# A change to a kernel

A Trainium2 kernel in raw Bass. Each change is traced through the code before it is run; then its result is given, and at the end why.

## The inputs

From the reference program:

~~~python
D_MODEL = 1024
BATCH = 1
SEQ = 256
DEPTH = 2
BLOCK = 128
EPS = 1e-6
NEG = -1e30
MLA_HEADS = 8
MLA_Q_RANK = 256
MLA_KV_RANK = 128
MLA_NOPE = 64
MLA_ROPE = 32
MLA_V = 64
MLA_WIDTH = MLA_HEADS * MLA_V
ROPE_THETA = 10000.0
SWA_HEADS = 8
SWA_KV_HEADS = 2
SWA_GROUP = SWA_HEADS // SWA_KV_HEADS
SWA_HEAD_DIM = 64
SWA_WINDOW = 128
SWA_WIDTH = SWA_HEADS * SWA_HEAD_DIM
SWA_KV_WIDTH = SWA_KV_HEADS * SWA_HEAD_DIM
DIFF_HEADS = 4
DIFF_HEAD_DIM = 64
DIFF_WIDTH = DIFF_HEADS * 2 * DIFF_HEAD_DIM
REL_BUCKETS = 32
REL_MAX_DIST = 128
REL_HEADS = SWA_HEADS + DIFF_HEADS
N_BRANCH = 3
IN_SPLITS = (MLA_Q_RANK, MLA_KV_RANK, MLA_ROPE, MLA_WIDTH,
             SWA_WIDTH, SWA_KV_WIDTH, SWA_KV_WIDTH, SWA_WIDTH,
             DIFF_WIDTH, DIFF_WIDTH, DIFF_WIDTH, DIFF_WIDTH,
             N_BRANCH * D_MODEL)
IN_COLS = sum(IN_SPLITS)
N_EVEN = (DEPTH + 1) // 2
N_ODD = DEPTH // 2
LRU_WIDTH = D_MODEL // 2
LRU_BLOCKS = 8
LRU_BLOCK = LRU_WIDTH // LRU_BLOCKS
TOP_K = 2
def setup_inputs(seed=0):
    out = dict(first_inputs(seed))
    for name, value in second_inputs(seed + 1).items():
        if name != "x":
            out[name + "_2"] = value
    return out
def setup_inputs(seed=0):
    import zlib
    import numpy as np
    out = dict(_drawn_inputs(seed))
    spreads = {}
    factors = {'g_q': 4.65,
     'sink': 8.0,
     'norm_mix_2': 2.936,
     'norm_ffn_2': 2.77,
     'norm_final_2': 8.11,
     'ev_ga_b_2': 8.0,
     'ev_gx_b_2': 8.0,
     'ev_f_b_2': 15.131,
     'od_gate_b_2': 5.156,
     'od_head_norm_2': 4.667}
    for name, (base, spread) in spreads.items():
        noise = np.random.default_rng([zlib.crc32(name.encode()), seed]).standard_normal(out[name].shape)
        drawn = base * np.exp(spread * noise) if base else spread * noise
        out[name] = __import__('jax').numpy.asarray(drawn.astype(out[name].dtype))
    for name, factor in factors.items():
        out[name] = (out[name] * factor).astype(out[name].dtype)
    return out
~~~

## The kernel

This version passes the check below. Parts that the changes do not touch are left out, as marked.

~~~python
from contextlib import ExitStack
import numpy as np
import concourse.bass as bass
from concourse import mybir
F32 = mybir.dt.float32
F32R = mybir.dt.float32r
I32 = mybir.dt.int32
U32 = mybir.dt.uint32
ALU = mybir.AluOpType
ACT = mybir.ActivationFunctionType
AX_X = mybir.AxisListType.X
P = 128
# ... lines 13 to 47 left out
    before = (j < i)
# ... lines 49 to 56 left out
    def tick(self, sem, *step, by=1):
        self.counts[sem.name] = self.counts.get(sem.name, 0) + by
        self.counts[(sem.name, *step)] = self.counts[sem.name]
        return by
    def when(self, sem, *step):
        return self.known.get((sem.name, *step), 1)
def two_blocks(nc, A, C, out, known):
    _, S, D = A["x"].shape
    L = A["w_in"].shape[0]
    KD, NT = D // P, S // P
    FF = A["ev_ffn_w1_2"].shape[2]
    NE, _, FE = A["od_exp_w1_2"].shape[1:]
    SLOT, RING = 2048, 6
    ticks = Ticks(known)
    tick, when = ticks.tick, ticks.when
# ... lines 72 to 82 left out
    def sem(name):
        return ctx.enter_context(nc.semaphore(name))
# ... lines 85 to 138 left out
    probs = split(sq_flat, 4, NT, S)
# ... lines 140 to 166 left out
    before, iota = mean[256], mean[128]
# ... lines 168 to 235 left out
        rows.append((dst, ap, n, vec_at[name] + n))
    for name in ("g_pre", "g_post", "b_ada", "norm_mix_2", "norm_ffn_2"):
        vector_rows(name, A[name].rearrange("l (c p) -> (l c) p", p=P), A[name].shape[0] * A[name].shape[1] // P, rowsA)
    vector_rows("norm_final_2", A["norm_final_2"].rearrange("(c p) -> c p", p=P), KD, rowsA)
    NA = rows[-1][3]
    for name in ("g_q", "g_kv", "g_sub", "ev_conv_b_2", "ev_ga_b_2", "ev_gx_b_2", "ev_lambda_2", "od_gate_b_2",
                 "od_head_norm_2"):
        vector_rows(name, A[name].rearrange("l (c p) -> (l c) p", p=P), A[name].shape[0] * A[name].shape[1] // P, rowsB)
    vector_rows("ev_conv_w_2", A["ev_conv_w_2"].rearrange("l t (c p) -> (l t c) p", p=P), 16, rowsB)
    NB = rows[-1][3] - NA
    def vec(name, i, n=1):
        a = vec_at[name] + i
        return vecs[:, a:a + n]
    cursor = [0]
    def few(n):
        cursor[0] += n
        assert cursor[0] <= 512
        return small[:, cursor[0] - n:cursor[0]]
    c_act, c_t = few(8), few(8)
    modsum, mod, gain, gpost = few(24), few(24), few(8), few(8)
    sink = few(L * 8)
    rel_bias_sb = few(12)[0:32, :]
    iota8 = few(8)
    lamv, lamp, lame = split(few(4 * L), 4, L), few(2 * L), few(2 * L)
    nlam, gsub = few(L), few(L)
    mx, nmx, den, rden, esink, scl = (split(few(8), 4, 2) for _ in range(6))
    fb, eps, group_head = few(1), few(1), few(1)
    halfb, nsp = few(8), few(4)
    lru_s, lru_p = few(4), few(4)
    KINDS, ROOM = (False, True, False, False, True, False), P // 2
    assert not KINDS[-1]
    AHEAD = len(KINDS)
    MAXI, SHARES = NE + 5, 3
    assert 2 * S < 4 * (P + 1)
    route = split(few(16 * 8), 16, 8)
    item_pos, item_gate = split(few(NT * (MAXI + 1)), NT, MAXI + 1), split(few(NT * (MAXI + 1)), NT, MAXI + 1)
    item_expert, item_count = few(MAXI + 1), few(1)
    slot_gate = few(1)
    second_id = few(MAXI - NE)
    rtok = few(8)
    ssum = few(2)
    expert_pos, expert_gate = split(few(NT * NE), NT, NE), split(few(NT * NE), NT, NE)
    tokens_of, room, item_order = few(8), few(8), few(8)
    loaded_rows, loaded_bias, loaded_tables = sem("loaded_rows"), sem("loaded_bias"), sem("loaded_tables")
    loaded_block2 = sem("loaded_block2")
    loaded_gla, loaded_moe = sem("loaded_gla"), sem("loaded_moe")
    x_in, ident_in = sem("x_in"), sem("ident_in")
    lines_out, table_in = sem("lines_out"), sem("table_in")
    slot_loaded = [sem(f"slot_loaded{i}") for i in range(RING)]
    consts_set, rows_ready = sem("consts_set"), sem("rows_ready")
    psum_ready = sem("psum_ready")
    act_step, dve_step, ada_step = sem("act_step"), sem("dve_step"), sem("ada_step")
    weighted_step = sem("weighted_step")
    x_ready, h_ready, sq_ready, rstd_ready = sem("x_ready"), sem("h_ready"), sem("sq_ready"), sem("rstd_ready")
    upper_ready, lower_ready = sem("upper_ready"), sem("lower_ready")
    h_upper_ready, h_split = sem("h_upper_ready"), sem("h_split")
    left_hi_ready, left_ready = sem("left_hi_ready"), sem("left_ready")
    piece_hi_ready, piece_ready = sem("piece_hi_ready"), sem("piece_ready")
    lame_ready, root_ready = sem("lame_ready"), sem("root_ready")
# ... lines 295 to 301 stand in the diff
    stat_ready, probT_ready, o_ready = sem("stat_ready"), sem("probT_ready"), sem("o_ready")
    oc_ready, y_ready, yo_ready = sem("oc_ready"), sem("y_ready"), sem("yo_ready")
    o_upper_ready, o_split = sem("o_upper_ready"), sem("o_split")
    lru_act, lru_dve, lru_pool = sem("lru_act"), sem("lru_dve"), sem("lru_pool")
    flog_spread, clog_sum, clog_rows = sem("flog_spread"), sem("clog_sum"), sem("clog_rows")
    clog_ready, hidden_ready, silu_ready = sem("clog_ready"), sem("hidden_ready"), sem("silu_ready")
    gla_act, gla_dve, gstate_ready = sem("gla_act"), sem("gla_dve"), sem("gstate_ready")
    gscore_ready, go_ready = sem("gscore_ready"), sem("go_ready")
    route_ready, route_act = sem("route_ready"), sem("route_act")
    tok_ready, loaded_norm = sem("tok_ready"), sem("loaded_norm")
    pos_ready = sem("pos_ready")
    item_products, item_scalar, item_vector = sem("item_products"), sem("item_scalar"), sem("item_vector")
    expert_loaded = [sem(f"expert_loaded{i}") for i in range(ERING)]
    own_scalar, own_products, own_vector = sem("own_scalar"), sem("own_products"), sem("own_vector")
    last_scalar, last_products, last_vector = sem("last_scalar"), sem("last_products"), sem("last_vector")
    stored = sem("stored")
    stream = []
    where = {}
    loaded_at = []
    def item(key, src, shape=None, copies=None):
        n = len(stream)
        where[key] = n
        shape = shape or tuple(src.shape[1:])
        assert int(np.prod(shape)) <= SLOT
        at = (n % RING) * SLOT
        tile = split(ring[:, at:at + int(np.prod(shape))], *shape)
        copies = copies(tile) if copies else [(tile, src)]
        stream.append((tile, copies))
        loaded_at.append((loaded_at[n - RING] if n >= RING else 0) + 16 * len(copies))
    def cols(name, l, a, b, k=None):
        w = A[name][l]
        return w.rearrange("(k p) n -> p k n", p=P)[:, :, a:b]
    ADA_FIRST, ADA_BEHIND = (0, 2, 1), 3
    ADA_ROWS = ADA_FIRST + (ADA_BEHIND,)
    ADA_LATER = {("ukv", 0): (0, 4), ("zb1", 0): (0, 5), ("qc1", 0): (1, 0)}
    ADA_SPREAD = {("gcols", 0, 0): (1, 2), ("gcols", 0, 3): (1, 3), ("gcols", 0, 5): (1, 1),
                  ("gcols", 1, 0): (1, 4), ("gcols", 1, 3): (1, 5)}
    ADA_UNITS = [u for _, u in ADA_LATER.items()]
    ADA_SLOW = [u for _, u in ADA_SPREAD.items()]
    def ada_tiles(lu, i):
        for j in (2 * i, 2 * i + 1):
            item(("ada", lu, j), cols("w_ada", lu, 256 * j, 256 * j + 256))
    def ada_halves(i):
        w = A["w_ada"][0].rearrange("(a k p) n -> a p k n", a=2, p=P)
        for a in range(2):
            item(("ada", 0, 2 * i + a), w[a][:, :, 512 * i:512 * i + 512])
    def ada_items(key, l):
        if (key, l) in ADA_LATER:
            ada_tiles(*ADA_LATER[key, l])
    for l in range(L):
        if l == 0:
            for i in ADA_FIRST:
                ada_halves(i)
        edges = [("cq", 0, 256), ("ckv", 256, 416), ("za", 416, 672), ("za1", 672, 928), ("qb", 928, 1440),
                 ("kvb", 1440, 1696), ("zb", 1696, 2208), ("qc", 2208, 2464),
                 ("qc1", 2464, 2720), ("kc", 2720, 2976), ("kc1", 2976, 3232), ("vc", 3232, 3488),
                 ("vc1", 3488, 3744), ("zc", 3744, 4000), ("zc1", 4000, 4256)]
        for key, a, b in edges:
            if key in ("qb", "zb"):
# ... lines 361 to 480 left out
    unit_no = {u[:3]: n for n, u in enumerate([u for l in range(L) for u in units(l)])}
    turned = [u[:3] for l in range(L) for u in units(l) if u[3]]
    turn_no = {u: n for n, u in enumerate(turned)}
    SCALE = {"a": float(HEAD + ROPE) ** -0.5, "b": HEAD ** -0.5, "c": HEAD ** -0.5, "f": HEAD ** -0.5}
# ... lines 485 to 561 left out
    def _(pe):
# ... lines 563 to 587 left out
        def mean_square(key, n, scale, tile=sq, first=0, halfway=lambda: None):
            b = claim("gemm", ("ms", *key), rstd_ready, *key)
            for k in range(n):
                pe.wait_ge(sq_ready, when(sq_ready, *key, k))
                m = nc.tensor.matmul(b[:, 0:S], mean[scale], tile[:, first + k], start=(k == 0), stop=(k == n - 1))
# ... lines 593 to 595 left out
        def token_square(b, at, tile, k, scale, start, stop):
            for t in range(NT):
                m = nc.tensor.matmul(b[:, at + t:at + t + 1], tile[:, k, P * t:P * t + P], mean[scale][:, 0:1],
# ... lines 599 to 613 left out
        def keep_busy(n):
            b = order["attn"][turn["attn"] % 4]
            pe.wait_ge(*busy[b])
            for _ in range(n):
# ... lines 618 to 630 left out
        def project(*targets, fresh=None):
# ... lines 632 to 636 left out
            for k in range(KD):
                if fresh:
                    pe.wait_ge(h_split, when(h_split, *fresh, k))
                for b, (hi, lo), (key, _, (tile, j)) in zip(banks, weights, targets):
# ... lines 641 to 696 left out
                if k % 4 == 0:
                    w = take("ada", 0, 2 * i + k // 4)
                group = slice(32 * (k % 4), 32 * (k % 4) + 32)
                m = nc.tensor.matmul(b[group], c_act[:, k:k + 1].broadcast_to([P, 32]), w[:, k % 4],
                                     start=k < 4, stop=k >= 4, skip_group_check=True)
            m.then_inc(psum_ready, wrote("modrow", i))
            for a in range(2):
                release("ada", 0, 2 * i + a)
        def turn_modulation(i):
            b = claim("attn", ("mod", 0, i), modsum_ready, 0, i)
            pe.wait_ge(modrow_ready, when(modrow_ready, i))
            for j in range(4):
                m = nc.tensor.matmul(b[:, j:j + 1], ada_rows[:, ADA_ROWS.index(i) % 2, P * j:P * j + P], group_head,
                                     start=True, stop=True)
            m.then_inc(psum_ready, wrote("mod", 0, i))
        def turn_vectors():
            pe.wait_ge(loaded_rows, when(loaded_rows, "all"))
            b = claim("gemm", ("vecs",), vecs_ready, "all")
            nc.tensor.transpose(b[:, 0:NA], rowsA[0:NA, :], ident[0:NA, 0:NA])
            m = nc.tensor.transpose(b[:, NA:NA + NB], rowsB[0:NB, :], ident[0:NB, 0:NB])
            m.then_inc(psum_ready, wrote("vecs"))
        pe.wait_ge(ident_in, when(ident_in, "all"))
        pe.wait_ge(c_in, when(c_in, "c"))
        b = claim("gemm", ("c",), vecs_ready, "c_act")
        nc.tensor.transpose(b[:, 0:KD], c_rows, ident[0:KD, 0:KD]).then_inc(psum_ready, wrote("c"))
        pe.wait_ge(x_in, when(x_in, "x"))
        for t in range(NT):
            for g in range(2):
                b = claim("gemm", ("xT", t, g), x_ready, "in", t, g)
                for c in range(4):
                    m = nc.tensor.transpose(b[:, P * c:P * c + P], xin[:, t, (4 * g + c) * P:(4 * g + c) * P + P], ident)
                m.then_inc(psum_ready, wrote("xT", t, g))
        pe.wait_ge(vecs_ready, when(vecs_ready, "c_act"))
        modulation_rows(ADA_ROWS[0])
        pe.wait_ge(consts_set, when(consts_set, "mean"))
        mean_square(("pre", 0), KD, 1024, halfway=turn_vectors)
        pe.wait_ge(consts_set, when(consts_set, "head"))
        def scores(u):
            br, l, i, _ = u
            b = claim("attn", ("s", br, l, i), exp_ready, "exp", br, l, i)
            pe.wait_ge(rope_ready, when(rope_ready, "q", l, i))
            pe.wait_ge(proj_ready, when(proj_ready, "kn", l, 3))
            pe.wait_ge(proj_ready, when(proj_ready, "krows", l))
            for t in range(NT):
                m = nc.tensor.matmul(b[:, S * t:S * t + S], q_full(i)[0:HEAD + ROPE, P * t:P * t + P], k_full(i)[0:HEAD + ROPE],
                                     start=True, stop=True)
            m.then_inc(psum_ready, wrote("s", br, l, i))
        def pair_scores(*pair):
            banks = [claim("attn", ("s", br, l, i), scored, br, l, i) for br, l, i, _ in pair]
            br, l = pair[0][0:2]
            pe.wait_ge(proj_ready, when(proj_ready, "kb" if br == "b" else "kc", l, 0 if br == "b" else 3))
            for t in range(NT):
                for half, (b, (_, _, i, _)) in enumerate(zip(banks, pair)):
                    r, tok = slice(HEAD * half, HEAD * half + HEAD), slice(P * t, P * t + P)
                    q, k = (qb[r, i % 4, tok], kb[r]) if br == "b" else (qc[r, i // 2, tok], kc[r, i // 2])
                    m = nc.tensor.matmul(b[:, S * t:S * t + S], q, k, start=True, stop=True)
                    if t == NT - 1:
                        m.then_inc(psum_ready, wrote("s", br, l, i))
        def turn_probs(u):
            br, l, i, _ = u
            b = claim("attn", ("t", br, l, i), probT_ready, br, l, i)
            pe.wait_ge(prob_ready, when(prob_ready, br, l, i))
            p = probs[:, unit_no[br, l, i] % 4]
            for t in range(NT):
                for k in range(NT):
                    m = nc.tensor.transpose(b[:, S * k + P * t:S * k + P * t + P], p[:, t, P * k:P * k + P], ident)
            m.then_inc(psum_ready, wrote("t", br, l, i))
        def values(u):
            br, l, i, _ = u
            b = claim("attn", ("o", br, l, i), oc_ready, "sq", l, i // 2)
            pe.wait_ge(probT_ready, when(probT_ready, br, l, i))
            pe.wait_ge(proj_ready, when(proj_ready, "vc", l, 1))
            pT = probsT[:, turn_no[br, l, i] % 2]
            for k in range(NT):
                m = nc.tensor.matmul(b[:, 0:S], vc[:, k, P * (i // 2):P * (i // 2) + P], pT[:, k],
                                     start=(k == 0), stop=(k == NT - 1))
            m.then_inc(psum_ready, wrote("o", br, l, i))
        def pair_values(u, w):
            br, l, i, _ = w
            b = claim("attn", ("o", br, l, i), o_ready, br, l, i)
            pe.wait_ge(probT_ready, when(probT_ready, br, l, i))
            pe.wait_ge(proj_ready, when(proj_ready, *(("va", l, 1) if br == "a" else ("vb", l))))
            for k in range(NT):
                for half, (_, _, j, _) in enumerate((u, w)):
                    at = HEAD * (j if br == "a" else half)
                    m = nc.tensor.matmul(b[HEAD * half:HEAD * half + HEAD, 0:S], (va if br == "a" else vb)[:, k, at:at + HEAD],
                                         probsT[:, turn_no[br, l, j] % 2, k], start=(k == 0), stop=(k == NT - 1),
                                         skip_group_check=True)
            m.then_inc(psum_ready, wrote("o", br, l, i))
        def run_units(us, between, behind):
            for n in range(len(us) + 2):
                if n < len(us):
                    if us[n][0] == "a":
                        scores(us[n])
                    elif n % 2 == 0:
                        pair_scores(us[n], us[n + 1])
                    between(n)
                else:
                    behind(n - len(us))
                if n > 2 and n % 2 and us[n - 2][0] != "c":
                    pair_values(us[n - 3], us[n - 2])
                if 0 < n <= len(us) and us[n - 1][3]:
                    turn_probs(us[n - 1])
                if n > 1 and us[n - 2][0] == "c" and us[n - 2][3]:
                    values(us[n - 2])
        wo_slot = {}
        def branch_out(br, l, c):
            if br != "c":
                tile, j = ("wo" + br, l, c // 4), c // 2 % 2
                n, col = first[tile] + j, slice(P * (c % 2), P * (c % 2) + P)
                if c == 0:
                    pe.wait_ge(o_split, when(o_split, br, l))
                if c % 2 == 0:
                    pe.wait_ge(lower_ready, when(lower_ready, n))
                b = claim("gemm", ("wo" + br, l, c), y_ready, br, l, c)
                hi, lo = upper_tile(n), upper_source(n)[1]
                for k in range(4):
                    m = product(b[:, 0:S], (hi[:, k, col], lo[:, k, col]), [o_[:, k] for o_ in o_parts(br)], k == 0, k == 3)
                m.then_inc(psum_ready, wrote("wo" + br, l, c))
                if c % 2:
                    upper_used[n] = ticks.counts["psum_ready"]
                if c % 4 == 3:
                    release(*tile)
# ... lines 820 to 978 left out
        def fox_turn(i):
            b = claim("gemm", ("t", "f", i), probT_ready, "f", i)
            pe.wait_ge(prob_ready, when(prob_ready, "f", i))
            p = probs[:, i % 4].rearrange("p a b -> p (a b)")
# ... lines 983 to 1447 left out
    def _(act):
# ... lines 1449 to 1457 left out
        nc.scalar.activation(c_t, b[:, 0:KD], ACT.Tanh, scale=0.5).then_inc(act_step, tick(act_step, "c"))
        def modulation(l, i):
# ... lines 1460 to 1462 left out
            nc.scalar.activation(modsum[:, 4 * i:4 * i + 4], b[:, 0:4], ACT.Copy)\
                .then_inc(modsum_ready, tick(modsum_ready, l, i))
        def modulation_row(i):
# ... lines 1466 to 1469 left out
            nc.scalar.activation(ada_rows[:, n % 2], b, ACT.Copy).then_inc(modrow_ready, tick(modrow_ready, i))
# ... lines 1471 to 1483 left out
        def piece_upper(n):
            if n >= len(pieces):
                return
            i = where[pieces[n][0]]
            act.wait_ge(slot_loaded[i % RING], loaded_at[i])
            if n >= PIECES:
                act.wait_ge(psum_ready, piece_used[n - PIECES])
            src = piece_source(n)
            nc.scalar.activation(piece_tiles(n, *src.shape[1:])[0], src, ACT.Copy)\
                .then_inc(piece_hi_ready, tick(piece_hi_ready, n))
        def form_upper(n):
            if n >= len(uppers):
                return
            i = where[uppers[n][0]]
            act.wait_ge(slot_loaded[i % RING], loaded_at[i])
            if n >= PIECES:
                act.wait_ge(psum_ready, upper_used[n - PIECES])
            nc.scalar.activation(upper_tile(n), upper_source(n)[0], ACT.Copy)\
                .then_inc(upper_ready, tick(upper_ready, n))
        def form_behind(tile, j):
            form_upper(first[tile] + j + PIECES)
        def left_upper(key, k, src, *ready, into=left_hi):
            act.wait_ge(*ready)
            nc.scalar.activation(into[:, k], src, ACT.Copy).then_inc(left_hi_ready, tick(left_hi_ready, *key, k))
        def row_root(*key, slot):
            b = psum(act, "r", *key, 0)
            nc.scalar.activation(rstd[:, slot], b[:, 0:S], ACT.Copy).then_inc(rstd_row, tick(rstd_row, *key))
        def pair_uppers(key):
            for c in range(0, KD, 2):
                act.wait_ge(h_ready, when(h_ready, *key, c + 1))
                nc.scalar.activation(left_hi[:, c:c + 2], h[:, c:c + 2], ACT.Copy)\
                    .then_inc(left_hi_ready, two(left_hi_ready, *key, c))
        def root(*key, slot=0):
            b = psum(act, "ms", *key)
            nc.scalar.activation(rstd[:, slot], b[:, 0:S], ACT.Sqrt, bias=eps)\
                .then_inc(root_ready, tick(root_ready, *key))
        def token_root(*key, first=0, n=NT):
            b = psum(act, "ms", *key)
            nc.scalar.activation(rtok[:, first:first + n], b[:, 0:n], ACT.Sqrt, bias=eps)\
                .then_inc(root_ready, tick(root_ready, *key))
        def root_table():
            nc.scalar.activation(ssum[:, 0:1], eps, ACT.Sqrt, bias=eps)
        def copy_out(key, dst, n=S):
            b = psum(act, *key)
            nc.scalar.activation(dst, b[0:dst.shape[0], 0:n], ACT.Copy).then_inc(proj_ready, tick(proj_ready, *key))
        def half_tanh(key, dst):
            b = psum(act, *key)
            nc.scalar.activation(dst, b[:, 0:S], ACT.Tanh, scale=0.5).then_inc(tanh_ready, tick(tanh_ready, *key))
        def exps(u):
            br, l, i, _ = u
            n = unit_no[br, l, i]
            act.wait_ge(stat_ready, when(stat_ready, br, l, i))
            src = bank[known.get(("bank", "s", br, l, i), 0)] if br == "a" else None
            for t in range(NT):
                s = src[:, S * t:S * t + S] if br == "a" else sbias[:, n % 2, t]
                m = nc.scalar.activation(probs[:, n % 4, t], s, ACT.Exp, bias=nmx[:, n % 4, t:t + 1],
                                         scale=SCALE["a"] if br == "a" else 1.0, accum_out=den[:, n % 4, t:t + 1])
                if t == NT - 1 and br != "b":
                    m.then_inc(exp_ready, tick(exp_ready, "exp", br, l, i))
# ... lines 1543 to 1548 stand in the diff
            b = psum(act, "t", br, l, i)
            if n >= 2:
                act.wait_ge(psum_ready, when(psum_ready, "o", *valued(*turned[n - 2])))
            src = split(b, 2 * NT, P)
            nc.scalar.activation(split(probsT[:, n % 2].rearrange("p a b -> p (a b)"), 2 * NT, P),
                                 src if br == "a" else src[:, :, ::-1], ACT.Copy)\
                .then_inc(probT_ready, tick(probT_ready, br, l, i))
        def squared_out(u):
            br, l, i, _ = u
            if br == "c":
                b = psum(act, "o", br, l, i)
                nc.scalar.activation(subsq[:, i // 2], b[:, 0:S], ACT.Square)\
                    .then_inc(sq_ready, tick(sq_ready, "sub", l, i // 2, 0))
                nc.scalar.activation(o["c"][:, i // 2], b[:, 0:S], ACT.Copy)\
# ... lines 1563 to 1568 stand in the diff
                if 0 < n <= len(us) and us[n - 1][3]:
                    turned_out(us[n - 1])
                if n >= len(us):
                    form_upper(first["wob", us[0][1], 0] + n - len(us))
                if n > 1 and us[n - 2][3]:
                    squared_out(us[n - 2])
        def gate_share(l, n):
            half_tanh(("gcols", l, n), gates[:, n])
            form_behind(("gcols", l, n // 2), n % 2)
            if n in (19, 23):
                upper_rows("a" if n == 19 else "b", l)
            if (l, n) in SLOW_SUMS:
                modulation(*SLOW_SUMS[l, n])
        def upper_rows(br, l):
            act.wait_ge(o_ready, when(o_ready, "b", l, 7))
            nc.scalar.activation(o_parts(br)[0], o[br], ACT.Copy).then_inc(o_upper_ready, tick(o_upper_ready, br, l))
        for l in range(L):
            pair_squares(("pre", l), x, lambda k: (x_ready, when(x_ready, "in", NT - 1, 1) if l == 0 else
                                                   when(x_ready, "l", l - 1, k)))
            if l == 0:
                modulation_row(ADA_ROWS[0])
                root("pre", l)
            else:
                token_root("pre", l)
                for k in range(KD):
                    act.wait_ge(h_ready, when(h_ready, "pre", l, k))
                    nc.scalar.activation(h_hi(k), h[:, k], ACT.Identity, bias=mod[:, k:k + 1])\
                        .then_inc(h_upper_ready, tick(h_upper_ready, "pre", l, k))
            if l == 0:
                def rows_upper(c):
                    act.wait_ge(h_ready, when(h_ready, "pre", l, c + 1))
                    nc.scalar.activation(h_hi(c, 2), h[:, c:c + 2], ACT.Copy)\
                        .then_inc(h_upper_ready, two(h_upper_ready, "pre", l, c))
                modulation(0, ADA_ROWS[0])
                modulation_row(ADA_ROWS[1])
                modulation(0, ADA_ROWS[1])
                for c in (0, 2):
                    rows_upper(c)
                modulation_row(ADA_ROWS[2])
                modulation(0, ADA_ROWS[2])
                for n in range(2):
                    form_upper(n)
                modulation_row(ADA_ROWS[3])
                modulation(0, ADA_ROWS[3])
                for c in (4, 6):
                    rows_upper(c)
                for n in range(2, PIECES):
                    form_upper(n)
            for c, key in enumerate((("cq", l, 0), ("cq", l, 1), ("ckv", l, 0))):
                b = psum(act, *key)
                name = ("q", l, c) if c < 2 else ("kv", l, 0)
                nc.scalar.activation(sq[:, c], b[:, 0:S], ACT.Square).then_inc(sq_ready, tick(sq_ready, *name))
                copy_out(key, cq[:, c])
                form_behind((key[0], l), key[2])
            copy_out(("kr", l), krope)
            form_behind(("ckv", l), 1)
            if l == 0:
                act.wait_ge(const_ready, when(const_ready, "lines"))
                act.dma_start(scratch, lines[0:12, :]).then_inc(lines_out, tick(lines_out, "all", by=16))
# ... lines 1628 to 1638 left out
            def reversed_rows(name, c, dst):
                b = psum(act, name, l, c)
                nc.scalar.activation(split(dst, NT, P), split(b[:, 0:S], NT, P)[:, :, ::-1], ACT.Copy)\
# ... lines 1642 to 1644 left out
            def two_heads(name, c, dst):
                b = psum(act, name, l, c)
                nc.scalar.activation(dst(2 * c)[0:HEAD], b[0:HEAD, 0:S], ACT.Copy)
                nc.scalar.activation(dst(2 * c + 1)[0:HEAD], b[HEAD:P, 0:S], ACT.Copy)\
# ... lines 1649 to 1670 left out
            if l == 0:
                modulation(0, 4)
                act.wait_ge(lru_dve, when(lru_dve, "lam_abs"))
                nc.scalar.activation(lru_p, lru_p, ACT.Exp, scale=-1.0).then_inc(lru_act, tick(lru_act, "lam"))
# ... lines 1675 to 1685 left out
            for j in range(2):
                b = psum(act, "vc", l, j)
                nc.scalar.activation(vc[:, :, 256 * j:256 * j + 256], b.rearrange("p (t n) -> p t n", t=NT), ACT.Copy)\
# ... lines 1689 to 1693 left out
            nc.scalar.activation(kn[HEAD:HEAD + ROPE], every, ACT.Copy)
            nc.scalar.activation(gates[HEAD:HEAD + ROPE, 20:24], every, ACT.Copy)\
# ... lines 1696 to 1707 left out
            for c in range(KD):
                act.wait_ge(y_ready, when(y_ready, "sum", l, c))
                nc.scalar.activation(h_hi(c), gates[:, c], ACT.Copy).then_inc(h_upper_ready, tick(h_upper_ready, "y", l, c))
            act.wait_ge(mod_ready, when(mod_ready, "gpost", l))
            for c in range(KD):
                b = psum(act, "out", l, c)
                nc.scalar.activation(sq[:, c], b[:, 0:S], ACT.Square, scale=0.5)\
                    .then_inc(sq_ready, tick(sq_ready, "post", l, c))
                nc.scalar.activation(yo[:, c], b[:, 0:S], ACT.Copy, scale=gpost[:, c:c + 1])\
# ... lines 1717 to 1740 left out
        def rows_out(name, c, dst):
            b = psum(act, name, c)
            nc.scalar.activation(dst[0:HEAD, 0, c], b[0:HEAD, 0:S], ACT.Copy)
            nc.scalar.activation(dst[HEAD:P, 1, c], b[HEAD:P, 0:S], ACT.Copy)\
                .then_inc(proj_ready, tick(proj_ready, name, c))
        def lru_gate(g, c):
            b = psum(act, "lru", g, c)
            nc.scalar.activation((rg, ig)[g][:, c], b[:, 0:S], ACT.Tanh, scale=0.5,
# ... lines 1749 to 1753 left out
        nc.scalar.activation(tmp[:, 0], tmp[:, 0], ACT.Exp, scale=-1.0).then_inc(lru_act, tick(lru_act, "fexp"))
# ... lines 1755 to 1775 left out
        nc.scalar.activation(conv[:, :, 0:S], conv[:, :, 0:S], ACT.Tanh, scale=float(np.sqrt(2.0 / np.pi)))\
# ... lines 1777 to 1780 left out
        nc.scalar.activation(ug, ug, ACT.Sqrt, scale=-1.0).then_inc(lru_act, tick(lru_act, "root"))
        def fox_exps(i):
            n, b = i % 4, bank[known.get(("bank", "s", "f", i), 0)]
            p = probs[:, n].rearrange("p a b -> p (a b)")
            act.wait_ge(stat_ready, when(stat_ready, "f", i))
            for t, (a_, b_) in enumerate(((0, P), (P, 3 * P))):
                m = nc.scalar.activation(p[:, a_:b_], b[:, a_:b_], ACT.Exp, bias=nmx[:, n, t:t + 1], scale=SCALE["f"],
                                         accum_out=den[:, n, t:t + 1])
            m.then_inc(exp_ready, tick(exp_ready, "exp", "f", i))
        def fox_turned(i):
# ... lines 1791 to 1793 left out
            nc.scalar.activation(probsT[:, i % 2].rearrange("p a b -> p (a b)")[:, 0:3 * P], b[:, 0:3 * P], ACT.Copy)\
# ... lines 1795 to 1798 left out
        def fox_v(j):
            b = psum(act, "vf", j)
            nc.scalar.activation(vf[:, :, 256 * j:256 * j + 256], b.rearrange("p (t n) -> p t n", t=NT), ACT.Copy)\
# ... lines 1802 to 1850 left out
        def values_out(j):
            b = psum(act, "gv", j)
            nc.scalar.activation(gv[:, :, 256 * j:256 * j + 256], b.rearrange("p (t n) -> p t n", t=NT), ACT.Copy)\
# ... lines 1854 to 1856 left out
        def head_decays(hd):
            act.wait_ge(gla_dve, when(gla_dve, "b", hd))
            nc.scalar.activation(qdec[:, hd], glog[:, hd], ACT.Exp).then_inc(gla_act, tick(gla_act, "eb", hd))
            nc.scalar.activation(kintra[:, hd], glog[:, hd], ACT.Exp, scale=-1.0)\
                .then_inc(gla_act, tick(gla_act, "enb", hd))
            nc.scalar.activation(decay[:, hd], glog[:, hd, 63:256:64], ACT.Exp).then_inc(gla_act, tick(gla_act, "decay", hd))
            for n in range(CHUNKS):
                nc.scalar.activation(kstate[:, hd, 64 * n:64 * n + 64], glog[:, hd, 64 * n:64 * n + 64], ACT.Exp,
                                     scale=-1.0, bias=glog[:, hd, 64 * n + 63:64 * n + 64])\
# ... lines 1866 to 1873 left out
        nc.scalar.activation(kintra, kintra, ACT.Exp, scale=-1.0).then_inc(gla_act, tick(gla_act, "exp"))
# ... lines 1875 to 1885 left out
        def keys_out(p):
            b = psum(act, "kst", p)
            nc.scalar.activation(kstate_t[:, 2 * p:2 * p + 2].rearrange("p a b c -> p (a b c)"), b, ACT.Copy)\
# ... lines 1889 to 1892 left out
        def head_out(hd):
# ... lines 1894 to 1898 left out
            nc.scalar.activation(go[:, 2 * hd:2 * hd + 2].rearrange("p a b -> p (a b)"), b, ACT.Copy)\
# ... lines 1900 to 1922 left out
        def piece_of_expert(i, q, *freed):
# ... lines 1924 to 1926 left out
            nc.scalar.activation(w_hi[q % HIS], ring_slot(q), ACT.Copy)\
# ... lines 1928 to 1932 left out
        def token_copy(name, dst, t, g, **how):
            b = psum(act, name + "tok", t, g)
            nc.scalar.activation(dst[:, t, 512 * g:512 * g + 512], b, ACT.Copy, **how)\
# ... lines 1936 to 1938 left out
        for g in range(2):
            for t in range(NT):
                token_copy("h", h_tok, t, g, scale=rtok[:, t:t + 1])
        psum(act, "gather", 0)
        nc.scalar.activation(xe_light[:, 0:4], split(bank[7], 4, P)[:, :, 0:ROOM], ACT.Copy)\
# ... lines 1944 to 1947 left out
        def results_out(i, after_light):
            act.wait_ge(item_scalar, at(item_scalar, i, "gateT", items=-1))
            done = item_products, at(item_products, i, "half", NH - 1, items=-1)
            if after_light:
                act.wait_ge(*done)
                return nc.scalar.activation(y_rows[:, 0:512], bank[4], ACT.Copy, scale=slot_gate)
            for n, finished in enumerate([(item_products, at(item_products, i, "bank", items=-1)), done]):
                act.wait_ge(*finished)
                m = nc.scalar.activation(y_rows[:, 512 * n:512 * n + 512], bank[4 + n], ACT.Copy, scale=slot_gate)
            return m
        def gates_out(i):
            act.wait_ge(item_products, at(item_products, i, "gateT"))
            return nc.scalar.activation(gate_sink, bank[7][:, 0:S], ACT.Copy, accum_out=slot_gate)
        def rows_out(i, n, packed):
            act.wait_ge(item_products, at(item_products, i, "gather", n))
            b = split(bank[GB[n]], 4, P)
            if packed:
                return nc.scalar.activation(xe_light[:, 4 * n:4 * n + 4], b[:, :, 0:ROOM], ACT.Copy)
            return nc.scalar.activation(xe_hi[:, 4 * n:4 * n + 4], b, ACT.Copy)
        def expert_item(i, packed=False, after_light=False):
            for q, (w, blk, half) in enumerate(halves):
# ... lines 1969 to 1973 left out
                for step, n in after(q):
# ... lines 1975 to 1982 left out
                    elif step == "hT":
                        act.wait_ge(item_products, at(item_products, i, "turned", n))
                        nc.scalar.activation(hT[n % 2][0], split(bank[6], 4, P), ACT.Copy)\
# ... lines 1986 to 1993 left out
        def light_item(i, packed, after_light, first=False):
            owed = Owed(item_scalar)
            for q in range(NH):
                owed.skip("hi", q)
                for step, n in after(q):
# ... lines 1999 to 2012 left out
                    elif step == "hT" and leads(n):
# ... lines 2014 to 2016 left out
                        owed.count(nc.scalar.activation(hT_light[g % 2][:, few_], split(bank[6], 4, P)[:, few_], ACT.Copy),
# ... lines 2018 to 2031 left out
        for half, finished in enumerate((("bank",), ("half", NH - 1))):
            act.wait_ge(item_products, at(item_products, 0, *finished, items=-1))
            nc.scalar.activation(y_rows[:, 512 * half:512 * half + 512], bank[4 + half], ACT.Copy, scale=slot_gate)\
                .then_inc(own_scalar, tick(own_scalar, "y", half))
        act.wait_ge(own_products, when(own_products, 1, NT - 1))
        nc.scalar.activation(slot_gate, eps, ACT.Copy, scale=0.0).then_inc(own_scalar, tick(own_scalar, "none"))
# ... lines 2038 to 2047 left out
        nc.scalar.activation(y_rows[:, 0:512], bank[4], ACT.Copy, scale=slot_gate).then_inc(last_scalar, tick(last_scalar, "y"))
        for t in range(NT):
# ... lines 2050 to 2053 left out
            nc.scalar.activation(ssum[:, t:t + 1], ssum[:, t:t + 1], ACT.Sqrt, scale=1.0 / D, bias=eps)\
                .then_inc(last_scalar, tick(last_scalar, "root", t))
    @block.vector
    def _(dve):
        V = nc.vector
# ... lines 2059 to 2125 left out
            dve.wait_ge(lame_ready, when(lame_ready, "lame"))
            for l in range(L):
                link(V.tensor_tensor(nlam[:, l:l + 1], lame[:, 2 * l + 1:2 * l + 2], lame[:, 2 * l:2 * l + 1], ALU.subtract))
                V.tensor_scalar(nlam[:, l:l + 1], nlam[:, l:l + 1], -lam_init(l), None, ALU.add)
                V.tensor_scalar(gsub[:, l:l + 1], vec("g_sub", l), 1.0 - lam_init(l), None, ALU.mult)\
                    .then_inc(dve_step, tick(dve_step, "lam"))
        def inverse_root(*key, slot=0):
            dve.wait_ge(root_ready, when(root_ready, *key))
            V.reciprocal(rstd[:, slot], rstd[:, slot])\
                .then_inc(rstd_ready, tick(rstd_ready, *key))
            dve.wait_ge(rstd_ready, when(rstd_ready, *key))
            return rstd[:, slot]
        def inverse_tokens(*key, first=0, n=NT):
            dve.wait_ge(root_ready, when(root_ready, *key))
            V.reciprocal(rtok[:, first:first + n], rtok[:, first:first + n]).then_inc(rstd_ready, tick(rstd_ready, *key))
        def spread_root(*key, first=0):
            return psum(dve, "r", *key, first)
        def twice(r):
            return r.unsqueeze(1).broadcast_to([P, 2, S])
        def two(s, *key):
            tick(s, *key[:-1], key[-1])
            tick(s, *key[:-1], key[-1] + 1)
            return 2
        def gate(name, dst, *key):
            dve.wait_ge(tanh_ready, when(tanh_ready, name, *key))
            V.scalar_tensor_tensor(dst, dst, 1.0, bank_of(name, *key)[:, 0:S], ALU.add, ALU.mult)\
                .then_inc(z_ready, tick(z_ready, name, *key))
        def lower(*tiles):
            for tile, j in tiles:
                n = first.get(tile, len(uppers)) + j
                if n >= len(uppers):
                    continue
                dve.wait_ge(upper_ready, when(upper_ready, n))
                src, dst = upper_source(n)
                V.tensor_tensor(dst, src, upper_tile(n).bitcast(F32), ALU.subtract)\
                    .then_inc(lower_ready, tick(lower_ready, n))
        def both(name, l, *at):
            return [((name, l, *at), j) for j in range(2)]
        def stats(u):
            br, l, i, _ = u
            n = unit_no[br, l, i]
            b = psum(dve, "s", br, l, i)
            src = b.rearrange("p (t k) -> p t k", t=NT)
            if br != "a":
                for t in range(NT):
                    bias = table[:, i if br == "b" else 8 + i // 2, P * (1 - t):P * (1 - t) + S]
                    m = V.scalar_tensor_tensor(sbias[:, n % 2, t], src[:, t], SCALE[br], bias, ALU.mult, ALU.add)
                m.then_inc(scored, tick(scored, br, l, i))
                dve.wait_ge(scored, when(scored, br, l, i))
                src = sbias[:, n % 2]
            link(V.tensor_reduce(mx[:, n % 4], src, AX_X, ALU.max))
            if br == "b":
                link(V.tensor_scalar(mx[:, n % 4], mx[:, n % 4], sink[:, 8 * l + i:8 * l + i + 1], None, ALU.max))
            V.tensor_scalar(nmx[:, n % 4], mx[:, n % 4], -SCALE["a"] if br == "a" else -1.0, None, ALU.mult)\
                .then_inc(stat_ready, tick(stat_ready, br, l, i))
        def normalise(u):
            br, l, i, last = u
            n = unit_no[br, l, i]
            dve.wait_ge(exp_ready, when(exp_ready, "exp", br, l, i))
# ... lines 2185 to 2190 stand in the diff
                link(V.tensor_scalar(scl[:, n % 4], r, nlam[:, l:l + 1], None, ALU.mult))
                for t in range(NT):
                    m = V.scalar_tensor_tensor(p[:, t], p[:, t], scl[:, n % 4, t:t + 1], probs[:, (n - 1) % 4, t],
                                               ALU.mult, ALU.add)
            else:
                for t in range(NT):
                    m = V.tensor_scalar(p[:, t], p[:, t], r[:, t:t + 1], None, ALU.mult)
            if last:
                m.then_inc(prob_ready, tick(prob_ready, br, l, i))
            else:
                link(m)
        def output(u):
            br, l, i, _ = u
            if valued(br, l, i) != (br, l, i) or br == "c":
                return
            c = i // 2 if br == "a" else i % 4
            b = psum(dve, "o", br, l, i)
            V.scalar_tensor_tensor(o[br][:, c], b[:, 0:S], 0.5, z[br][:, c], ALU.mult, ALU.mult)\
                .then_inc(o_ready, tick(o_ready, br, l, i))
        def lower_rows(br, l):
            hi, lo = o_parts(br)
            dve.wait_ge(o_upper_ready, when(o_upper_ready, br, l))
            V.tensor_tensor(lo, o[br], hi.bitcast(F32), ALU.subtract).then_inc(o_split, tick(o_split, br, l))
        def run_units(us):
            for n in range(len(us) + 2):
                if 0 < n <= len(us):
                    normalise(us[n - 1])
                if n < len(us):
                    stats(us[n])
                if 0 < n <= 20:
                    lower((("gcols", us[0][1], (n + 3) // 2), (n + 3) % 2))
                if n == 21:
                    lower_rows("a", us[0][1])
                if n > 20:
                    lower((("woa", us[0][1], (n - 21) // 2), (n - 21) % 2))
                for step in SLOW_STEPS.get((us[0][1], n), ()):
                    modulation_step(*step)
                if n > 1 and us[n - 2][3]:
                    output(us[n - 2])
        def decay_rates():
            dve.wait_ge(lru_act, when(lru_act, "lam"))
            link(V.tensor_scalar(lru_s, lru_p, 2.0, None, ALU.add))
            link(V.reciprocal(lru_s, lru_s))
            link(V.tensor_tensor(lru_s, lru_s, lru_p, ALU.mult))
            link(V.tensor_tensor(lru_p, lru_s, lru_s, ALU.mult))
            link(V.memset(nsp, 1.0 / 17.0))
            for n in range(15, 0, -2):
                link(V.tensor_tensor(nsp, nsp, lru_p, ALU.mult))
                link(V.tensor_scalar(nsp, nsp, 1.0 / n, None, ALU.add))
            link(V.tensor_tensor(nsp, nsp, lru_s, ALU.mult))
            link(V.tensor_scalar(lru_p, vec("ev_lambda_2", 0, 4), -1.0, 0.0, ALU.mult, ALU.max))
            link(V.scalar_tensor_tensor(nsp, nsp, 2.0, lru_p, ALU.mult, ALU.add))
            link(V.tensor_scalar(nsp, nsp, -4.0, None, ALU.mult))
        def split_h(name, l, c, n=2):
            dve.wait_ge(h_upper_ready, when(h_upper_ready, name, l, c + n - 1))
            a = slice(c, c + n) if n > 1 else c
            m = V.tensor_tensor(h_lo[:, a], h[:, a], h_hi(c, n).bitcast(F32), ALU.subtract)
            m.then_inc(h_split, two(h_split, name, l, c) if n > 1 else tick(h_split, name, l, c))
        def split_y(l, c):
# ... lines 2250 to 2528 left out
        def fox_normalise(i):
            n = i % 4
            p = probs[:, n].rearrange("p a b -> p (a b)")
            dve.wait_ge(exp_ready, when(exp_ready, "exp", "f", i))
            link(V.reciprocal(rden[:, n], den[:, n]))
            V.tensor_scalar(p[:, 0:P], p[:, 0:P], rden[:, n, 0:1], None, ALU.mult)
            V.tensor_scalar(p[:, P:3 * P], p[:, P:3 * P], rden[:, n, 1:2], None, ALU.mult)\
                .then_inc(prob_ready, tick(prob_ready, "f", i))
# ... lines 2537 to 2717 left out
        link(V.reciprocal(mix[:, :, 3:4], mix[:, :, 2:3]))
# ... lines 2719 to 2933 left out
        for t in range(NT):
            dve.wait_ge(last_scalar, when(last_scalar, "root", t))
            V.reciprocal(ssum[:, t:t + 1], ssum[:, t:t + 1]).then_inc(last_vector, tick(last_vector, "rstd", t))
# ... lines 2937 to 2940 left out
    def _(pool_engine):
# ... lines 2942 to 2982 left out
        for e in range(2):
            own = 64 - 64 * e
            for dst, r, scale in ((qf, own, 1.0 / SCALE["f"]), (kf, own + 32, -1.0 / SCALE["f"])):
                G.tensor_scalar(dst[r:r + 32, e], clog[r:r + 32].unsqueeze(1).broadcast_to([32, 4, S]), scale, None,
# ... lines 2987 to 2989 left out
    def _(sp):
# ... lines 2991 to 3006 left out
        for n, (_, copies) in enumerate(stream):
# ... lines 3008 to 3062 left out
def kernel(**inputs):
# ... lines 3064 to 3068 left out
    for _ in range(3):
        nc = bacc.Bacc("TRN2", target_bir_lowering=False, num_devices=1)
        A = {n: nc.dram_tensor(f"in_{n}", a.shape, mybir.dt.from_np(a.dtype), kind="ExternalInput").ap()
# ... lines 3072 to 3078 left out
~~~

## The check

Each version is built for the chip and then run in the instruction-level simulator with its race detector on. The run must end, and the outputs must be finite and agree with the reference within bounds. A version can fail by a data race, a semaphore race, a deadlock, NaN or inf, wrong values, a read of memory that it has not written, or a refusal by the build. The simulator fills memory that was never written with NaN and refuses most reads of bytes that still belong to an earlier tile.

## Change 1, to the kernel above

~~~diff
--- before.py
+++ after.py
@@ -295,7 +295,7 @@
     rstd_row = sem("rstd_row")
     vecs_ready, mod_ready, const_ready = sem("vecs_ready"), sem("mod_ready"), sem("const_ready")
     ada_ready, modsum_ready = sem("ada_ready"), sem("modsum_ready")
-    proj_ready = sem("proj_ready")
+    proj_ready, sum_turned = sem("proj_ready"), sem("sum_turned")
     tanh_ready, modrow_ready, c_in = sem("tanh_ready"), sem("modrow_ready"), sem("c_in")
     z_ready, cn_ready, rope_ready = sem("z_ready"), sem("cn_ready"), sem("rope_ready")
     scored, exp_ready, prob_ready = sem("scored"), sem("exp_ready"), sem("prob_ready")
@@ -1543,6 +1543,13 @@
             if br == "b":
                 nc.scalar.activation(esink[:, n % 4], nmx[:, n % 4], ACT.Exp, bias=sink[:, 8 * l + i:8 * l + i + 1])\
                     .then_inc(exp_ready, tick(exp_ready, "exp", br, l, i))
+        def normalised(u):
+            br, l, i, _ = u
+            n = unit_no[br, l, i]
+            act.wait_ge(sum_turned, when(sum_turned, br, l, i))
+            for t in range(NT):
+                m = nc.scalar.activation(probs[:, n % 4, t], probs[:, n % 4, t], ACT.Copy, scale=rden[:, n % 4, t:t + 1])
+            m.then_inc(prob_ready, tick(prob_ready, br, l, i))
         def turned_out(u):
             br, l, i, _ = u
             n = turn_no[br, l, i]
@@ -1563,6 +1570,8 @@
                     .then_inc(oc_ready, tick(oc_ready, "sq", l, i // 2))
         def run_units(us, between):
             for n in range(len(us) + 2):
+                if 0 < n <= len(us) and us[n - 1][0] != "c":
+                    normalised(us[n - 1])
                 if n < len(us):
                     exps(us[n])
                     between(n)
@@ -2185,6 +2194,9 @@
             d = den[:, n % 4]
             if br == "b":
                 link(V.tensor_tensor(d, d, esink[:, n % 4], ALU.add))
+            if br != "c":
+                V.reciprocal(rden[:, n % 4], d).then_inc(sum_turned, tick(sum_turned, br, l, i))
+                return
             link(V.reciprocal(rden[:, n % 4], d))
             p, r = probs[:, n % 4], rden[:, n % 4]
             if br == "c" and last:
~~~

### Trace

1. The hunks, in order.
 - Hunk 1 adds a semaphore, `sum_turned`, beside `proj_ready`.
 - Hunk 2 adds `normalised(u)` on the ScalarE queue. It waits on `sum_turned`, scales `probs[:, n % 4, t]` in place by `rden[:, n % 4, t:t + 1]`, and increments `prob_ready`.
 - Hunk 3 calls `normalised(us[n - 1])` at the head of each ScalarE `run_units` trip for units that are not "c".
 - Hunk 4 makes VectorE's `normalise` stop after the reciprocal for "a" and "b", with an increment of `sum_turned`. The "c" path stays on VectorE, with its own `prob_ready` increment.

2. `sum_turned`. Its only increment is `V.reciprocal(rden[:, n % 4], d).then_inc(sum_turned, tick(sum_turned, br, l, i))` on VectorE. Its only wait is `act.wait_ge(sum_turned, when(sum_turned, br, l, i))`. One queue produces it, one step per "a" or "b" unit in unit order, so the values 1, 2, 3 match run order. The printed names stay below the 256 semaphores that the Trainium skill gives per core, of which some are reserved, though some lines are left out. Nothing printed shows a shortage.

3. Is the ScalarE instruction legal? It is an ACTIVATE with function Copy, SBUF to SBUF, and a per-partition `[P, 1]` scale. The Trainium skill's ScalarE page says scale may be an immediate or a `[128,1]` pointer operand. `rden` is `[P, 4, 2]`, so `t:t + 1` gives `[P, 1]`. Input and output are the same elements. Legal.

4. Data order on `probs`, `den` and `rden`.
 - `exps(us[n])` writes `probs` and `den`. For "a", `exp_ready` rides on the t = 1 exponential; for "b" it rides on the later `esink` activation. VectorE waits `exp_ready`, then the reciprocal increments `sum_turned`, then ScalarE reads. So the ScalarE read of its own `probs` result lies behind a semaphore chain, not behind issue order alone.
 - For "b" the add into `d` goes through `link` before the reciprocal, as in the old path. The `link` body is left out.
 - Next write of `rden[:, n % 4]`: unit n + 4, after `exp_ready` of that unit, which ScalarE posts after `normalised` of unit n in its strict FIFO. Closed.
 - Next write of `den[:, n % 4]`: `exps` of unit n + 4, on a queue that has already waited for `sum_turned` of unit n. Closed.
 - A "c" unit with `last` reads `probs[:, (n - 1) % 4]`, its "c" partner's slot, which `normalised` never touches.

5. Does the new wait lock the pair at the first trips? Trip 0: ScalarE runs `exps(0)` after VectorE's `stats(0)`. Trip 1: ScalarE waits `sum_turned` = 1. VectorE's trip 1 begins with `normalise(us[0])`, which needs only `exp_ready` of unit 0, already posted. VectorE then does `stats(us[1])`, and ScalarE goes on to `exps(1)` and later `turned_out(us[0])`, whose transposes wait on a `prob_ready` that ScalarE has already issued. No cycle here.

6. `prob_ready` values. Before the change every increment was on VectorE: "a", "b", "c" of each layer, then "f". Now "a" and "b" come from ScalarE, "c" and "f" from VectorE. What does `tick` give them?
 `self.counts[sem.name] = self.counts.get(sem.name, 0) + by` and `self.counts[(sem.name, *step)] = self.counts[sem.name]`. The value of a step is the running total in the order the Python code ticks. `when` returns that recorded number from an earlier build of `for _ in range(3)`. So the number equals the run-time count only if tick order is run order.

7. The tick order. The whole ScalarE function, `def _(act)`, stands before `@block.vector`, and each holds a full loop over layers. L is at least 2: `ADA_LATER` has `("qc1", 0): (1, 0)`, the layer loop has `if l == 0 ... else`, and DEPTH = 2. Taking eight "a" and eight "b" units per layer from `MLA_HEADS` and `SWA_HEADS`, with each one turned:
 - ScalarE ticks layer 0 "a" and "b": 1 to 16.
 - ScalarE ticks layer 1 "a" and "b": 17 to 32.
 - VectorE then ticks layer 0 "c", one per `last` unit. With four differential heads of two units each, these are 33 to 36, and layer 1's are 37 to 40. "f" follows.

8. The run in layer 0. That "b" is over before the end of the layer fits `upper_rows`, which waits `o_ready` of "b", 7 at gate 19. The units are taken as "a", "b", then "c".
 - Unit 0: PE's `turn_probs` waits `prob_ready` >= 1, and ScalarE posts 1. A middle unit, "b" head 0, waits 9 and gets 9. The last "b" waits 16 and gets 16.
 - First "c" unit with `last`: VectorE posts its increment, and the semaphore stands at 17. PE's `pe.wait_ge(prob_ready, when(prob_ready, br, l, i))` asks for 33.

9. Can anything raise it from 17 to 33? The remaining layer 0 "c" units on VectorE could give at most 20. The sixteen others recorded before 33 are layer 1's `normalised`, on ScalarE. ScalarE reaches layer 1 only after layer 0's `turned_out` of this "c" unit, whose `b = psum(act, "t", br, l, i)` waits for the transpose that PE has not issued. PE waits for ScalarE's layer 1, and ScalarE waits for PE's layer 0. The cycle is closed.

10. Does it depend on which function is traced first? If VectorE's were traced first, both layers' "c" steps and "f" would take the low numbers, and the first "a" unit would wait for increments that come long after it. That hangs too. Nor does the unit order within a layer help: as the functions are traced here, layer 1's ScalarE steps are counted before layer 0's VectorE ones.

11. Could a semaphore race on `prob_ready` be met before the hang? Up to the stop, ScalarE's 16 increments precede VectorE's first "c" increment, because that one waits for `exp_ready` of a "c" unit, which ScalarE issues after `normalised` of the last "b". The increments up to the stop are therefore ordered. Layer 1's "a" and "b" waits, with values too low for their place, would be passed early by the wrong increments, but the run never gets there.

12. Weighing. Operands, buffers and `sum_turned` hold. The fault is `prob_ready` being fed from two queues while its step values follow trace order. The first layer 0 "c" transpose waits for about 33 with at most 20 obtainable, on every schedule. The forecast is a deadlock in layer 0's differential units.

Verdict before the run: it deadlocks (chance of passing: 3 in 100).

### Result

The version deadlocked.

~~~text
DeadlockException: Deadlock detected!
simulate(): machine quiescent with 25 timeline(s) still parked — deadlock:
  core 0 I-13134: parked on SemWait { wait: SyncWait { sync_type: semaphore, id: 118, ant_name: Some("psum_ready"), wait_mode: sem_ge_imm, wait_value: Some(136), wait_reg: None }, receive_overhead_ns: 4 }
  core 0 I-16105: parked on SemWait { wait: SyncWait { sync_type: semaphore, id: 152, ant_name: Some("exp_ready"), wait_mode: sem_ge_imm, wait_value: Some(20), wait_reg: None }, receive_overhead_ns: 7 }
  core 0 I-1880: parked on SemWait { wait: SyncWait { sync_type: semaphore, id: 153, ant_name: Some("prob_ready"), wait_mode: sem_ge_imm, wait_value: Some(33), wait_reg: None }, receive_overhead_ns: 29 }
[cut]
~~~

## Trying a fix

Step 9 found it: I-1880's wait for prob_ready at 33 is the first layer 0 "c" transpose, with layer 1's ScalarE ticks counted first. The psum_ready 136 and exp_ready 20 waits likely follow; the list is cut. ScalarE's "a" and "b" increments need their own semaphore.

~~~diff
--- before.py
+++ after.py
@@ -297,4 +297,5 @@
     ada_ready, modsum_ready = sem("ada_ready"), sem("modsum_ready")
     proj_ready, sum_turned = sem("proj_ready"), sem("sum_turned")
+    probs_scaled = sem("probs_scaled")
     tanh_ready, modrow_ready, c_in = sem("tanh_ready"), sem("modrow_ready"), sem("c_in")
     z_ready, cn_ready, rope_ready = sem("z_ready"), sem("cn_ready"), sem("rope_ready")
@@ -756,5 +757,6 @@
             br, l, i, _ = u
             b = claim("attn", ("t", br, l, i), probT_ready, br, l, i)
-            pe.wait_ge(prob_ready, when(prob_ready, br, l, i))
+            scaled = prob_ready if br == "c" else probs_scaled
+            pe.wait_ge(scaled, when(scaled, br, l, i))
             p = probs[:, unit_no[br, l, i] % 4]
             for t in range(NT):
@@ -1550,5 +1552,5 @@
             for t in range(NT):
                 m = nc.scalar.activation(probs[:, n % 4, t], probs[:, n % 4, t], ACT.Copy, scale=rden[:, n % 4, t:t + 1])
-            m.then_inc(prob_ready, tick(prob_ready, br, l, i))
+            m.then_inc(probs_scaled, tick(probs_scaled, br, l, i))
         def turned_out(u):
             br, l, i, _ = u
~~~

Each semaphore now has one producing queue whose trace order is its run order: ScalarE for "a" and "b", VectorE for "c" and "f". The wait in `normalised(us[n - 1])` asks less of VectorE than the `stat_ready` wait in `exps(us[n])`, so it should close no cycle. One more semaphore must fit, and a left-out wait on `prob_ready` for "a" or "b" would go wrong. Both risks look small. Chance of passing: 88 in 100.

The patched version passed the check.

The run confirms that the wait is met and every check passes; the patched version was not run on a chip. The patch cures the fault and takes nothing back: ScalarE still scales the "a" and "b" rows. Its cost is one semaphore. Giving "c" and "f" the new one instead would also serve. That I-1880 is the "c" transpose is an inference, since the message names no engine. The three hunks were tested only together.

## Why change 1 failed

The rule, from `tick` and `when`: a step's recorded total is its run-time count only if trace order is run order. Before the change every printed `prob_ready` increment sat on VectorE, whose one queue kept the two orders equal. A chip would hang too (not run): the waits are in the program, and the Trainium skill's page on hangs lists unsatisfiable semaphore waits as a cause.

The trace in hindsight. Steps 6 to 9 decided it. Step 4 has a false phrase, "which `normalised` never touches": units 16 and 17 use slots 0 and 1, which `normalised` rewrote earlier for units 12 and 13; harmless, because ScalarE's later `exps` refills them. Step 9's "at most 20" is a bound; the count at the stop is 17. Steps 7 and 8 took unit counts and the a, b, c order without the left-out `units`; the message fits them: `exps` has run for 19 units, so `exp_ready` 20 is outstanding. Step 11's second fault, layer 1 "a" and "b" waits from 17 passed early by layer 0's "c" increments, was not reached, and the patched version lacks it, since `probs_scaled` is posted by ScalarE alone.

To carry over. When a change moves some increments of a semaphore to another engine, and wait values come from a running count taken while tracing, recount them in trace order and compare with run order; where they differ, either make the recorded totals match the run order or put the two queues' increments on separate semaphores, with each wait on the semaphore that its increment uses.
